# A change to a kernel

A Trainium2 kernel in Tile. Each change is traced through the code before it is run; then its result is given, and at the end why.

## The inputs

From the reference program:

~~~python
D_MODEL = 1024
BATCH = 1
SEQ = 1024
DEPTH = 2
DEC_BATCH = 8
DEC_SEQ = 16
PAST_LEN = 256
CHUNK = 64
N_A_LAYERS = max(1, DEPTH // 2)
N_B_LAYERS = DEPTH - N_A_LAYERS
HEAD_DIM = 64
FOX_HEADS = D_MODEL // HEAD_DIM
SWA_Q_HEADS = D_MODEL // HEAD_DIM
SWA_KV_HEADS = SWA_Q_HEADS // 4
SWA_GROUP = SWA_Q_HEADS // SWA_KV_HEADS
WINDOW = 128
WIN_CHUNKS = WINDOW // CHUNK
Q_BLOCK = 128
D_FF = -(-(8 * D_MODEL) // (3 * 256)) * 256
PLE_DIM = 256
EPS = 1e-6
SCALE = HEAD_DIM ** -0.5
kernel_name = 'yoco_fox_swa_sink_streaming_step'
_drawn_inputs = setup_inputs
def setup_inputs(seed: int = 0) -> dict:
    key = jax.random.key(seed)
    it = iter(jax.random.split(key, 40))
    f32 = jnp.float32
    D = D_MODEL
    def nrm(shape, scale=1.0):
        return jax.random.normal(next(it), shape, f32) * scale
    def gain(shape):
        return 1.0 + 0.02 * nrm(shape)
    swa_buf = min(WINDOW, PAST_LEN)
    return {
        'x_prompt': nrm((BATCH, SEQ, D)),
        'x_sample': nrm((DEC_BATCH, DEC_SEQ, D)),
        'cache_fox_k': nrm((N_A_LAYERS, DEC_BATCH, PAST_LEN, FOX_HEADS, HEAD_DIM)),
        'cache_fox_v': nrm((N_A_LAYERS, DEC_BATCH, PAST_LEN, FOX_HEADS, HEAD_DIM)),
        'cache_fox_logf': jax.nn.log_sigmoid(4.0 + nrm((N_A_LAYERS, DEC_BATCH, PAST_LEN, FOX_HEADS))),
        'cache_swa_k': nrm((DEC_BATCH, swa_buf, SWA_KV_HEADS, HEAD_DIM)),
        'cache_swa_v': nrm((DEC_BATCH, swa_buf, SWA_KV_HEADS, HEAD_DIM)),
        'p_prompt': nrm((DEPTH, BATCH, SEQ, PLE_DIM)),
        'p_sample': nrm((DEPTH, DEC_BATCH, DEC_SEQ, PLE_DIM)),
        'norm_mix_pre': gain((DEPTH, D)),
        'norm_mix_post': gain((DEPTH, D)),
        'norm_ffn_pre': gain((DEPTH, D)),
        'norm_ffn_post': gain((DEPTH, D)),
        'fox_w_in': nrm((N_A_LAYERS, D, 3 * FOX_HEADS * HEAD_DIM + FOX_HEADS), D ** -0.5),
        'fox_b_f': jnp.linspace(1.0, 6.0, FOX_HEADS, dtype=f32)[None, :] + 0.01 * nrm((N_A_LAYERS, FOX_HEADS)),
        'fox_w_out': nrm((N_A_LAYERS, FOX_HEADS * HEAD_DIM, D), (FOX_HEADS * HEAD_DIM) ** -0.5),
        'swa_w_q': nrm((N_B_LAYERS, D, SWA_Q_HEADS * HEAD_DIM), D ** -0.5),
        'swa_sinks': nrm((N_B_LAYERS, SWA_Q_HEADS), 0.5),
        'swa_w_out': nrm((N_B_LAYERS, SWA_Q_HEADS * HEAD_DIM, D), (SWA_Q_HEADS * HEAD_DIM) ** -0.5),
        'kv_norm': gain((D,)),
        'swa_w_kv': nrm((D, 2 * SWA_KV_HEADS * HEAD_DIM), D ** -0.5),
        'ffn_w_gate': nrm((DEPTH, D, D_FF), D ** -0.5),
        'ffn_w_up': nrm((DEPTH, D, D_FF), D ** -0.5),
        'ffn_w_down': nrm((DEPTH, D_FF, D), D_FF ** -0.5),
        'ple_norm': gain((DEPTH, D)),
        'ple_w_gate': nrm((DEPTH, D, D), D ** -0.5),
        'ple_b_gate': nrm((DEPTH, D), 0.02),
        'ple_w_proj': nrm((DEPTH, PLE_DIM, D), PLE_DIM ** -0.5),
    }
def setup_inputs(seed=0):
    import zlib
    import numpy as np
    out = dict(_drawn_inputs(seed))
    spreads = {}
    factors = {'norm_ffn_pre': 2.679,
     'norm_ffn_post': 3.822,
     'swa_sinks': 48.658,
     'kv_norm': 23.084,
     'ple_norm': 200.0,
     'ple_b_gate': 200.0}
    for name, (base, spread) in spreads.items():
        noise = np.random.default_rng([zlib.crc32(name.encode()), seed]).standard_normal(out[name].shape)
        drawn = base * np.exp(spread * noise) if base else spread * noise
        out[name] = __import__('jax').numpy.asarray(drawn.astype(out[name].dtype))
    for name, factor in factors.items():
        out[name] = (out[name] * factor).astype(out[name].dtype)
    return out
~~~

## The kernel

This version passes the check below. Parts that the changes do not touch are left out, as marked.

~~~python
from contextlib import ExitStack
import numpy as np
import concourse.bass as bass
import concourse.tile as tile
from concourse import mybir
from concourse._compat import with_exitstack
F32 = mybir.dt.float32
F32R = mybir.dt.float32r
I32 = mybir.dt.int32
AF = mybir.ActivationFunctionType
ALU = mybir.AluOpType
MULT, ADD, SUB, MIN = ALU.mult, ALU.add, ALU.subtract, ALU.min
P = 128
D = 1024
KT = 8
SEQ = 1024
T = 1152
C = 384
NC3 = 3
H = 16
HD = 64
NB = 8
FFT = 22
BIG = 1e30
EPS = 1e-6
# ... lines 26 to 31 stand in the diff
def tile_kernel(ctx: ExitStack, tc: tile.TileContext, i, o, upto=99):
    nc = tc.nc
# ... lines 34 to 50 stand in the diff
    pp_d = dr.tile([2, D, T], F32, name="pp_d")
    h_d = dr.tile([D, T], F32, name="h_d")
    q2_d = dr.tile([D, T], F32, name="q2_d")
# ... lines 54 to 61 stand in the diff
    def round_r(eng, out, in_):
        if eng == "a":
            nc.scalar.copy(out, in_)
        elif eng == "v":
            nc.vector.tensor_copy(out, in_)
        else:
            nc.gpsimd.tensor_scalar(out, in_, 1.0, 1.0, op0=MULT, op1=MULT)
# ... lines 69 to 76 stand in the diff
            n = src.shape[-1]
            raw = wp.tile([P, 1024], F32, name="wraw", tag="wraw", bufs=2)
            nc.sync.dma_start(raw[:, :n], src)
            if gain is not None:
                k0, nk = gain[1], gain[2]
# ... lines 82 to 89 stand in the diff
        def get(self, k):
            while len(self.done) < min(len(self.specs), k + 1 + self.ahead):
                self.load(len(self.done))
            return self.done[k]
    def units(ap, gain=None):
        return [(ap[u], None if gain is None else (gain[0], *gain[1](u))) for u in range(ap.shape[0])]
    def mm3(ps, w, a, first, last):
        nc.tensor.matmul(ps, w[0], a[0], start=first, stop=False)
        nc.tensor.matmul(ps, w[0], a[1], start=False, stop=False)
        nc.tensor.matmul(ps, w[1], a[0], start=False, stop=last)
    def feat(ps, unit, a, nk=KT):
        hi = unit[0].rearrange("p (k c) -> p k c", c=P)
        lo = unit[1].rearrange("p (k c) -> p k c", c=P)
        for k in range(nk):
            mm3(ps, (hi[:, k, :], lo[:, k, :]), (a[0][:, k, :], a[1][:, k, :]),
                k == 0, k == nk - 1)
    def stats(src):
        acc = tp.tile([P, C], F32, name="acc", tag="acc", bufs=1)
        for k in range(KT):
            if k == 0:
                nc.scalar.activation(acc, src[:, k, :], AF.Square)
                continue
            sq = tp.tile([P, C], F32, name="sq", tag="sq", bufs=2)
# ... lines 113 to 118 stand in the diff
                             start=True, stop=True)
        v = tp.tile([R3, P], F32, name="rv", tag="rv", bufs=2)
        t = tp.tile([R3, P], F32, name="rt", tag="rt", bufs=2)
        y = tp.tile([R3, P], F32, name="ry", tag="ry", bufs=2)
        nc.vector.tensor_scalar(v, ps[:R3, :P], 1.0 / D, EPS, op0=MULT, op1=ADD)
        nc.vector.tensor_scalar(t.bitcast(I32), v.bitcast(I32), 1, None, op0=ALU.logical_shift_right)
        nc.vector.tensor_scalar(y.bitcast(I32), t.bitcast(I32), -1.0, RSQRT_MAGIC, op0=MULT, op1=ADD)
        for _ in range(3):
# ... lines 127 to 132 stand in the diff
                             start=j == 0, stop=j == 2)
        r = tp.tile([P, C], F32, name="rr", tag="rr", bufs=2)
        nc.scalar.copy(r, pr[:, :C])
        return r
    def normed(src, r, g):
        hi, lo = act_slot(F32R, "ahi"), act_slot(F32R, "alo")
        for k in range(KT):
            tmp = tp.tile([P, C], F32, name="tmp", tag="tmp", bufs=2)
            if g is None:
                nc.vector.tensor_tensor(tmp, src[:, k, :], r, MULT)
            else:
                nc.vector.scalar_tensor_tensor(tmp, src[:, k, :], gains[:, g, k:k + 1], r, MULT, MULT)
            round_r("a", hi[:, k, :], tmp)
            low_part(lo[:, k, :], tmp, hi[:, k, :])
        return hi, lo
# ... lines 148 to 158 left out
    def fm(dram, c):
        return dram[:, c * C:(c + 1) * C].rearrange("(k p) t -> p k t", p=P)
    def residual(y, r, g, hsrc, c):
        hv = fm(hsrc, c)
        for k in range(KT):
            st = tp.tile([P, C], F32, name="st", tag="st", bufs=2)
# ... lines 165 to 179 stand in the diff
        xt = act_slot(F32, "x")
        for k in range(0, KT, 2):
            dmaq[(k // 2) % 2].dma_start(xt[:, k:k + 2, :], fm(xT, c)[:, k:k + 2, :])
        return xt
    def ple_project(l, pw, c):
        praw, w2 = pw
        cs = slice(c * C, (c + 1) * C)
        phl = tp.tile([P, 2, 2, C], F32R, name="phl", tag="phl")
        round_r("a", phl[:, 0], praw[:, :, cs])
        low_part(phl[:, 1], praw[:, :, cs], phl[:, 0])
        for f in range(KT):
            fs = slice(f * P, (f + 1) * P)
            ps = psmm.tile([P, 512], F32, name="ps", tag="mm")
            for k, w in enumerate(w2):
                mm3(ps[:, :C], (w[0][:, fs], w[1][:, fs]), (phl[:, 0, k], phl[:, 1, k]),
                    k == 0, k == 1)
# ... lines 196 to 213 stand in the diff
    Wv = Weights(units(i["w_va"]) + units(i["w_vb"]) + units(i["w_vc"]))
# ... lines 215 to 220 stand in the diff
            for k in range(KT):
                if us[k // 2] is None:
                    us[k // 2] = Wv.get(4 * piece + k // 2)
                hi, lo = us[k // 2]
                ws = slice((k % 2) * n, (k % 2 + 1) * n)
                nc.tensor.matmul(ps[:, :n], ahi[:, k, ts], hi[:, ws], start=k == 0, stop=False)
                nc.tensor.matmul(ps[:, :n], ahi[:, k, ts], lo[:, ws], start=False, stop=False)
                nc.tensor.matmul(ps[:, :n], alo[:, k, ts], hi[:, ws], start=False, stop=k == KT - 1)
            ev = tp.tile([P, C], F32, name="ev", tag="ev", bufs=4)
# ... lines 230 to 234 left out
        if piece == 0:
# ... lines 236 to 245 left out
            nc.vector.tensor_tensor(s_, s_, e_, MULT)
            nc.vector.tensor_tensor(t_, s_, s_, MULT)
            nc.vector.tensor_scalar(e_, t_, 2.0 / 17, None, op0=MULT)
            for n_ in (15, 13, 11, 9, 7, 5, 3):
                nc.vector.scalar_tensor_tensor(e_, e_, 2.0 / n_, t_, ADD, MULT)
# ... lines 251 to 256 stand in the diff
            for half in range(2):
                ps = psmm.tile([P, 512], F32, name="ps", tag="mm")
                lo_t, hi_t = half * 512, half * 512 + 512
                blks = [j for j in range(NB) if j * P < hi_t]
                for j in blks:
                    t0 = max(lo_t, j * P)
# ... lines 263 to 273 left out
            nc.vector.tensor_tensor(nlf, lf[:, 8, :].unsqueeze(1).to_broadcast([P, 8, H]),
                                    bd.unsqueeze(2).to_broadcast([P, 8, H]), MULT)
            ps = psmm.tile([P, 512], F32, name="ps", tag="mm")
            nc.tensor.matmul(ps[:, :272], clf[:, 0, :], tri[:, :272], start=True, stop=False)
            nc.tensor.matmul(ps[:, 128:272], clf[:, 1, :], tri[:, :144], start=False, stop=False)
            nc.tensor.matmul(ps[:, 256:272], nlf.rearrange("p b h -> p (b h)"), tri16, start=False, stop=True)
# ... lines 280 to 301 stand in the diff
    pT = ph.enter_context(tc.tile_pool(name="pT", bufs=2, space=PSUM))
    pV = ph.enter_context(tc.tile_pool(name="pV", bufs=1, space=PSUM))
    cmask = tp.tile([P, P], F32, name="cmask", tag="cmask")
    nc.sync.dma_start(cmask, i["cmask"])
    oc = [act_slot(F32, "oc") for _ in range(NC3)]
    def split_dup(src_rows, name):
        raw = wp.tile([P, SEQ], F32, name=name, tag="wraw", bufs=2)
# ... lines 309 to 338 left out
            vn = tp.tile([16, 512], F32, name="vn", tag="vn", bufs=1)
            nc.sync.dma_start(vn, v_o[SEQ + b * 16:SEQ + (b + 1) * 16, g * 512:(g + 1) * 512])
            kc = tp.tile([P, 4, 256], F32, name="kc", tag="kc", bufs=1)
            nc.sync.dma_start(kc, i["ckT"][b, g * 512:(g + 1) * 512, :].rearrange("(k p) t -> p k t", p=P))
            vc = tp.tile([P, 2, 512], F32, name="vc", tag="vc", bufs=1)
# ... lines 344 to 382 left out
    def prep(hp):
        aux = ap_.tile([P, 3, SEQ], F32, name="aux", tag="act")
        vp = aux[:, 2, :].rearrange("p (j c) -> p j c", c=P)
        nc.sync.dma_start(vp, v_o[:SEQ, hp * P:(hp + 1) * P].rearrange("(j p) c -> p j c", p=P))
        st, FB, FD = [], [], []
        for e in range(2):
            h = 2 * hp + e
            rows = slice(h * HD, (h + 1) * HD)
            s = ap_.tile([P, 3, SEQ], F32R, name="qk", tag="act")
            raw = split_dup(q_d[rows, :SEQ], "qraw")
            round_r("p", s[:, 0, :], raw)
            nc.vector.tensor_tensor(s[HD:, 0, :], raw[HD:, :], s[HD:, 0, :].bitcast(F32), SUB)
            raw = split_dup(kT_o[rows, :SEQ], "kraw")
            round_r("p", s[:, 1, :], raw)
            low_part(s[:, 2, :], raw, s[:, 1, :])
            st.append(s)
            fb = tp.tile([P, SEQ], F32, name="FB", tag="FB", bufs=4)
            nc.sync.dma_start(fb, f_d[h:h + 1, :].to_broadcast([P, SEQ]))
            fd = aux[:, e, :].rearrange("p (j k) -> p j k", k=P)
            nc.gpsimd.tensor_tensor(fd, fb.rearrange("p (j k) -> p j k", k=P),
                                    cmask.unsqueeze(1).to_broadcast([P, NB, P]), ADD)
# ... lines 404 to 410 stand in the diff
            nxt = prep(hp + 1)
        for m in range(4):
# ... lines 413 to 424 stand in the diff
                        ps = pS.tile([P, 512], F32, name="S", tag="S")
                        wm = max(w, 256)
                        for part in (1, 2):
                            nc.tensor.matmul(ps[:, :wm], s[:, 0, qb * P:(qb + 1) * P], s[:, part, k0:k0 + wm],
                                             start=part == 1, stop=part == 2)
                        last = k0 + w == nk
# ... lines 431 to 437 left out
                            mo = tp.tile([P, 1], F32, name="mn", tag="mn", bufs=8)
# ... lines 439 to 448 left out
                        pt = pT.tile([P, 512], F32, name="pT", tag="T")
# ... lines 450 to 457 left out
            pv = pV.tile([P, 512], F32, name="pV", tag="V")
# ... lines 459 to 476 left out
    def layer_tail(l, oc):
        nonlocal tp, psmm, psst
        ph = ExitStack()
        tp = ph.enter_context(tc.tile_pool(name=f"tpt{l}", bufs=1))
        psmm = ph.enter_context(tc.tile_pool(name=f"mmt{l}", bufs=6, space=PSUM))
        psst = ph.enter_context(tc.tile_pool(name=f"stt{l}", bufs=2, space=PSUM))
        hprev = xT if l == 0 else h_d
        def split_o(c):
            hi, lo = act_slot(F32R, "ohi"), act_slot(F32R, "olo")
            for k in range(KT):
                round_r("a", hi[:, k, :], oc[c][:, k, :])
# ... lines 488 to 496 stand in the diff
        oa = [split_o(c) for c in range(NC3)]
        mix = [None] * NC3
        a = [None] * NC3
        def out_body(f, c, w, last):
            if mix[c] is None:
                mix[c] = act_slot(F32, "mix")
# ... lines 503 to 515 stand in the diff
                specs += [(i["w_gate"][l, f], None), (i["w_up"][l, f], None)]
            specs += [(i["w_down"][l, f], None) for f in (2 * g, 2 * g + 1)]
        W = Weights(specs, ahead=1)
        NG = FFT // 2
        y = [None] * NC3
        b = [None] * NC3
        for g in range(NG):
            u0 = 6 * g
# ... lines 524 to 534 stand in the diff
                hi = tp.tile([P, C], F32R, name="hhi", tag="hhi", bufs=6)
                lo = tp.tile([P, C], F32R, name="hlo", tag="hlo", bufs=6)
                with tc.high_priority(offset=HP):
                    nc.vector.tensor_tensor(hf, sil, pu[:, :C], MULT)
# ... lines 539 to 544 stand in the diff
                wd = [W.get(u0 + 4), W.get(u0 + 5)]
                for f in range(KT):
                    fs = slice(f * P, (f + 1) * P)
                    ps = psmm.tile([P, 512], F32, name="pd", tag="mm")
                    for fi in range(2):
                        mm3(ps[:, :C], (wd[fi][0][:, fs], wd[fi][1][:, fs]), hid[fi, c], fi == 0, fi == 1)
                    if g == 0:
                        nc.scalar.copy(y[c][:, f, :], ps[:, :C])
# ... lines 553 to 567 stand in the diff
                for fi, c in order:
                    gu(fi, c)
                for c in range(NC3):
                    down(c)
        def ple_body(f, c, w, last):
            fs, cs = slice(f * P, (f + 1) * P), slice(c * C, (c + 1) * C)
# ... lines 574 to 579 stand in the diff
            nc.vector.tensor_tensor(gt, gt, pp, MULT)
# ... lines 581 to 611 stand in the diff
            for e in range(2):
                kd = tp.tile([P, C], F32, name="kd", tag="hlo", bufs=6)
                er = slice(e * HD, (e + 1) * HD)
                nc.scalar.copy(kd[:HD, :], ps[er, :C])
                nc.vector.tensor_copy(kd[HD:, :], ps[er, :C])
                kv = 2 * u + e
                round_r("a", Ks[c][:, kv, 0, :], kd)
                low_part(Ks[c][:, kv, 1, :], kd, Ks[c][:, kv, 0, :])
        for blk in range(3):
            ts = slice(blk * P, (blk + 1) * P)
            ps = psmm.tile([P, 512], F32, name="ps", tag="mm")
            for k in range(KT):
                hi, lo = W.get(2 + k // 4)
                ws = slice((k % 4) * 256, (k % 4 + 1) * 256)
# ... lines 626 to 647 stand in the diff
    nc.vector.tensor_scalar(nsk, sk, -1.0, None, op0=MULT)
    skr = tp.tile([P, 2], F32, name="skr", tag="skr")
    nc.sync.dma_start(skr, i["sink_rows"])
    nskr = tp.tile([P, 2], F32, name="nskr", tag="nskr")
    nc.vector.tensor_scalar(nskr, skr, -1.0, None, op0=MULT)
    hm = tp.tile([P, P], F32, name="hm", tag="hm")
    nc.sync.dma_start(hm, i["hm"])
    sel = tp.tile([P, 64], F32, name="sel", tag="sel")
# ... lines 656 to 745 stand in the diff
        nc.vector.memset(z, 0.0)
# ... lines 747 to 753 stand in the diff
        nc.sync.dma_start(zf[:HD, :, 0:16], q2v[:HD, :, bt])
        nc.sync.dma_start(zf[HD:, :, 16:32], q2v[HD:, :, bt])
        kc = tp.tile([P, 2, 144], F32, name="kc", tag="kc", bufs=2)
        nc.sync.dma_start(kc[:, :, :128], i["sckT"][b].rearrange("(u p) t -> p u t", p=P))
        nc.sync.dma_start(kc[:, :, 128:], k2v[:, :, bt])
        vc = tp.tile([P, 256], F32, name="vc", tag="vc", bufs=2)
        nc.sync.dma_start(vc, i["scvf"][b])
        vn = tp.tile([16, 256], F32, name="vn", tag="vn", bufs=2)
        nc.sync.dma_start(vn, sv_o[SEQ + b * 16:SEQ + (b + 1) * 16, :])
# ... lines 763 to 773 stand in the diff
            pts = tp.tile([P, 256], F32, name="pts", tag="pts", bufs=2)
            nc.vector.tensor_copy(pts[:, :P], pt[:, :P])
            nc.scalar.copy(pts[:16, P:256], pt[:16, P:256])
            pv = pV.tile([P, 512], F32, name="sV", tag="V")
# ... lines 778 to 783 stand in the diff
            nc.sync.dma_start(fm(yT, c), oc[c])
        return
    ph, _ = layer_tail(1, oc)
    ph.close()
# ... lines 788 to 856 left out
    yT, kT, v, lf, skT, sv = (np.asarray(g[n]) for n in ("yT", "kT", "v", "logf", "skT", "sv"))
    y = yT.T
    k = kT.T
    sk = skT.T
# ... lines 861 to 884 left out
~~~

## The check

Each version is built for the chip and then run in the instruction-level simulator with its race detector on. The run must end, and the outputs must be finite and agree with the reference within bounds. A version can fail by a data race, a semaphore race, a deadlock, NaN or inf, wrong values, a read of memory that it has not written, or a refusal by the build. The simulator fills memory that was never written with NaN and refuses most reads of bytes that still belong to an earlier tile. Tile gives a tile its slot at its first write; tiles of one tag take their slots in the order in which the code first writes them, while other ready work may be reordered; a deadlock over slots is found when the kernel is built.

## Change 1, to the kernel above

~~~diff
--- before.py
+++ after.py
@@ -26,6 +26,12 @@
 RSQRT_MAGIC = float(0x5F3759DF)
 ROUND_MAGIC = 12582912.0
 HP = 1000
+def serpentine_order(keep):
+    rest = 8 - keep
+    loads = list(range(8)) + list(range(rest - 1, -1, -1)) + list(range(keep, 8))
+    back = [8 + rest - 1 - f if f < rest else f for f in range(8)]
+    third = [back[f] if f < keep else 8 + rest + f - keep for f in range(8)]
+    return loads, [list(range(8)), back, third]
 (G_MIX0, G_MIX1, G_POST0, G_POST1, G_FFN0, G_FFN1, G_FPOST0, G_FPOST1,
  G_PLE0, G_PLE1, G_KV, B_PLE0, B_PLE1) = range(13)
 @with_exitstack
@@ -34,17 +40,14 @@
     PSUM = bass.MemoryType.PSUM
     cp = ctx.enter_context(tc.tile_pool(name="cp", bufs=1))
     dr = ctx.enter_context(tc.tile_pool(name="dr", bufs=1, space=bass.MemoryType.DRAM))
-    wp = ctx.enter_context(tc.tile_pool(name="wp", bufs=6))
+    wp = ctx.enter_context(tc.tile_pool(name="wp", bufs=3))
     ap_ = ctx.enter_context(tc.tile_pool(name="ap", bufs=9))
     def const(name, shape):
         t = cp.tile(shape, F32, name=name, tag=name)
         nc.sync.dma_start(t, i[name])
         return t
-    gains = const("gains", [P, 13, KT])
-    ident = const("ident", [P, P])
     ones = cp.tile([P, P], F32, name="ones", tag="ones")
     nc.vector.memset(ones, 1.0)
-    row32 = const("row32", [P, 3, P])
     q_d = dr.tile([D, T], F32, name="q_d")
     f_d = dr.tile([H, SEQ], F32, name="f_d")
     fs_d = dr.tile([P, 272], F32, name="fs_d")
@@ -54,8 +57,6 @@
     xT, yT = i["xT"], o["yT"]
     kT_o, v_o, logf_o = o["kT"], o["v"], o["logf"]
     skT_o, sv_o = o["skT"], o["sv"]
-    nc.sync.dma_start(o["sck"], i["swa_ck"])
-    nc.sync.dma_start(o["scv"], i["swa_cv"])
     dmaq = [nc.sync, nc.scalar]
     def act_slot(dt, name):
         return ap_.tile([P, KT, C], dt, name=name, tag="act")
@@ -69,8 +70,8 @@
     def low_part(out, x, hi):
         nc.vector.tensor_tensor(out, x, hi.bitcast(F32), SUB)
     class Weights:
-        def __init__(self, specs, eng="a", ahead=2, gain=None):
-            self.specs, self.eng, self.ahead, self.gain = specs, eng, ahead, gain
+        def __init__(self, specs, eng="a", ahead=2, sets=2):
+            self.specs, self.eng, self.ahead, self.sets = specs, eng, ahead, sets
             self.done = []
         def load(self, k):
             src, gain = self.specs[k]
@@ -82,8 +83,9 @@
                 r3 = raw[:, :n].rearrange("p (k c) -> p k c", k=nk)
                 g = gains[:, gain[0], k0:k0 + nk].unsqueeze(2).to_broadcast([P, nk, n // nk])
                 nc.vector.tensor_tensor(r3, r3, g, MULT)
-            hi = wp.tile([P, 1024], F32R, name="whi", tag="whi")
-            lo = wp.tile([P, 1024], F32R, name="wlo", tag="wlo")
+            t = k % self.sets
+            hi = wp.tile([P, 1024], F32R, name="whi", tag=f"whi{t}")
+            lo = wp.tile([P, 1024], F32R, name="wlo", tag=f"wlo{t}")
             round_r(self.eng, hi[:, :n], raw[:, :n])
             low_part(lo[:, :n], raw[:, :n], hi[:, :n])
             self.done.append((hi, lo))
@@ -113,6 +115,7 @@
             nc.scalar.activation(sq, src[:, k, :], AF.Square)
             nc.vector.tensor_tensor(acc, acc, sq, ADD)
         R3 = 3 * 32
+        yield
         ps = psst.tile([P, 512], F32, name="pstat", tag="st")
         for j in range(3):
             nc.tensor.matmul(ps[32 * j:32 * j + 32, :P], ones[:, :32], acc[:, j * P:(j + 1) * P],
@@ -127,6 +130,7 @@
             nc.vector.tensor_tensor(t, y, y, MULT)
             nc.vector.scalar_tensor_tensor(t, t, -0.5, v, MULT, MULT)
             nc.vector.scalar_tensor_tensor(y, t, 1.5, y, ADD, MULT)
+        yield
         pr = psst.tile([P, 512], F32, name="prms", tag="st")
         for j in range(3):
             nc.tensor.matmul(pr[:, j * P:(j + 1) * P], row32[:R3, j, :], y,
@@ -165,15 +169,30 @@
             nc.sync.dma_start(st, hv[:, k, :])
             nc.vector.scalar_tensor_tensor(y[:, k, :], y[:, k, :], gains[:, g, k:k + 1], r, MULT, MULT)
             nc.vector.tensor_tensor(y[:, k, :], y[:, k, :], st, ADD)
+    class Chains:
+        def __init__(self):
+            self.live = []
+        def add(self, gen):
+            next(gen)
+            self.live.append(gen)
+        def tick(self):
+            for gen in list(self.live):
+                if next(gen, gen) is gen:
+                    self.live.remove(gen)
+        def until(self, ready):
+            while not ready():
+                self.tick()
+    chains = Chains()
     ph = ExitStack()
     tp = ph.enter_context(tc.tile_pool(name="tp1", bufs=1))
     psmm = ph.enter_context(tc.tile_pool(name="mm1", bufs=6, space=PSUM))
     psst = ph.enter_context(tc.tile_pool(name="st1", bufs=2, space=PSUM))
+    def p_load(l, praw, c):
+        cs = slice(c * C, (c + 1) * C)
+        nc.sync.dma_start(praw[:, :, cs], i["pT"][l][:, cs].rearrange("(k p) t -> p k t", p=P))
     def ple_load(l):
         praw = ap_.tile([P, 2, T], F32, name="praw", tag="act")
-        for c in range(NC3):
-            cs = slice(c * C, (c + 1) * C)
-            nc.sync.dma_start(praw[:, :, cs], i["pT"][l][:, cs].rearrange("(k p) t -> p k t", p=P))
+        p_load(l, praw, 0)
         W = Weights(units(i["w_pp"][l]), ahead=0)
         return praw, (W.get(0), W.get(1))
     def x_load(c):
@@ -196,18 +215,34 @@
             ev = tp.tile([P, C], F32, name="ev", tag="ev", bufs=4)
             nc.scalar.copy(ev, ps[:, :C])
             nc.sync.dma_start(pp_d[l][fs, cs], ev)
+            if f % 3 == 2:
+                with tc.high_priority(offset=HP):
+                    chains.tick()
     a = [None] * NC3
     pw = ple_load(0)
-    x0 = [x_load(c) for c in range(NC3)]
+    x0 = [x_load(0)]
+    gains = const("gains", [P, 13, KT])
+    row32 = const("row32", [P, 3, P])
+    p_load(0, pw[0], 1)
+    p_load(0, pw[0], 2)
+    x0 += [x_load(1), x_load(2)]
+    ident = const("ident", [P, P])
+    def first_norm(c):
+        r = yield from stats(x0[c])
+        a[c] = normed(x0[c], r, G_MIX0)
+    with tc.high_priority(offset=HP):
+        chains.add(first_norm(0))
     ple_project(0, pw, 0)
-    a[0] = normed(x0[0], stats(x0[0]), G_MIX0)
     ple_project(0, pw, 1)
+    chains.add(first_norm(1))
     ple_project(0, pw, 2)
-    a[1] = normed(x0[1], stats(x0[1]), G_MIX0)
     pw = ple_load(1)
-    for c in range(NC3):
+    p_load(1, pw[0], 1)
+    p_load(1, pw[0], 2)
+    ple_project(1, pw, 0)
+    chains.add(first_norm(2))
+    for c in range(1, NC3):
         ple_project(1, pw, c)
-    a[2] = normed(x0[2], stats(x0[2]), G_MIX0)
     bf = tp.tile([P, H], F32, name="bf", tag="bf")
     nc.sync.dma_start(bf, i["b_f"].to_broadcast([P, H]))
     lf = tp.tile([P, 9, H], F32, name="lf", tag="lf")
@@ -215,6 +250,7 @@
     for piece, (n, col) in enumerate(((272, 0), (384, 256), (384, 640))):
         us = [Wv.get(4 * piece + u) if u < 3 else None for u in range(4)]
         for blk in range(9):
+            chains.until(lambda: a[blk // 3] is not None)
             ahi, alo = a[blk // 3]
             ts = slice((blk % 3) * P, (blk % 3 + 1) * P)
             ps = psmm.tile([P, 512], F32, name="ps", tag="mm")
@@ -251,6 +287,7 @@
             nc.vector.scalar_tensor_tensor(e_, e_, 2.0, s_, ADD, MULT)
             nc.vector.tensor_tensor(lf, m_, e_, SUB)
             nc.sync.dma_start(logf_o.rearrange("(b p) h -> p b h", p=P), lf)
+        if piece == 1:
             tri = tp.tile([P, 1024], F32, name="tri", tag="tri")
             nc.sync.dma_start(tri, i["tri"])
             fsb = tp.tile([H, SEQ], F32, name="fsb", tag="fsb")
@@ -280,22 +317,7 @@
             fs = tp.tile([P, 272], F32, name="fs", tag="fs")
             nc.scalar.copy(fs, ps[:, :272])
             nc.sync.dma_start(fs_d, fs)
-    Wqk = Weights(units(i["w_qk"]))
-    for u in range(16):
-        for c in range(NC3):
-            ps = psmm.tile([P, 512], F32, name="ps", tag="mm")
-            feat(ps[:, :C], Wqk.get(u), a[c])
-            ev = tp.tile([P, C], F32, name="ev", tag="ev", bufs=4)
-            rows = slice((u // 2) * P, (u // 2 + 1) * P)
-            if u % 2 == 0:
-                nc.scalar.copy(ev, ps[:, :C])
-                nc.sync.dma_start(kT_o[rows, c * C:(c + 1) * C], ev)
-            else:
-                nc.scalar.activation(ev, ps[:, :C], AF.Copy, scale=-(HD ** -0.5))
-                nc.sync.dma_start(q_d[rows, c * C:(c + 1) * C], ev)
     ph.close()
-    if upto < 1:
-        return
     ph = ExitStack()
     tp = ph.enter_context(tc.tile_pool(name="tp2", bufs=1))
     pS = ph.enter_context(tc.tile_pool(name="pS", bufs=5, space=PSUM))
@@ -404,7 +426,24 @@
             FB.append(fb)
             FD.append(fd)
         return vp, st, FB, FD
-    nxt = prep(0)
+    Wqk = Weights(units(i["w_qk"]))
+    for u in range(16):
+        if u == 15:
+            nxt = prep(0)
+        for c in range(NC3):
+            ps = pS.tile([P, 512], F32, name="ps", tag="S")
+            feat(ps[:, :C], Wqk.get(u), a[c])
+            ev = tp.tile([P, C], F32, name="ev", tag="kc" if (3 * u + c) % 2 else "vc", bufs=1)
+            rows = slice((u // 2) * P, (u // 2 + 1) * P)
+            if u % 2 == 0:
+                nc.scalar.copy(ev, ps[:, :C])
+                nc.sync.dma_start(kT_o[rows, c * C:(c + 1) * C], ev)
+            else:
+                nc.scalar.activation(ev, ps[:, :C], AF.Copy, scale=-(HD ** -0.5))
+                nc.sync.dma_start(q_d[rows, c * C:(c + 1) * C], ev)
+    if upto < 1:
+        ph.close()
+        return
     for hp in range(8):
         vp, st, FB, FD = nxt
         if hp < 7:
@@ -413,12 +452,12 @@
             PT = []
             for e in range(2):
                 s = st[e]
-                pt_sb = [wp.tile([P, 4, 256], F32, name="PT", tag="wlo") for _ in range(1 + m // 2)]
+                pt_sb = [wp.tile([P, 4, 256], F32, name="PT", tag=f"wlo{e}") for _ in range(1 + m // 2)]
                 PT.append(pt_sb)
                 for qi in range(2):
                     qb = 2 * m + qi
                     nk = (qb + 1) * P
-                    tt = wp.tile([P, SEQ], F32, name="tt", tag="whi")
+                    tt = wp.tile([P, SEQ], F32, name="tt", tag=f"whi{qi}")
                     mn = None
                     for k0 in range(0, nk, 512):
                         w = min(512, nk - k0)
@@ -488,9 +527,8 @@
                 low_part(lo[:, k, :], oc[c][:, k, :], hi[:, k, :])
             return hi, lo
         def serpentine(ws, body):
-            order = list(range(KT)) + [1, 0] + [6, 7]
-            W = Weights([(ws[f], None) for f in order], ahead=1)
-            at = [list(range(KT)), [9, 8] + list(range(2, KT)), [9, 8, 2, 3, 4, 5, 10, 11]]
+            loads, at = serpentine_order(6)
+            W = Weights([(ws[f], None) for f in loads], ahead=1)
             for c in range(NC3):
                 for f in (range(KT) if c != 1 else reversed(range(KT))):
                     body(f, c, W.get(at[c][f]), (f == KT - 1) if c != 1 else (f == 0))
@@ -503,13 +541,24 @@
             ps = psmm.tile([P, 512], F32, name="ps", tag="mm")
             feat(ps[:, :C], w, oa[c])
             nc.scalar.copy(mix[c][:, f, :], ps[:, :C])
+            chains.tick()
             if last:
-                r = stats(mix[c])
-                residual(mix[c], r, G_POST0 + l, hprev, c)
-                nc.sync.dma_start(fm(h_d, c), mix[c])
-                r = stats(mix[c])
-                a[c] = normed(mix[c], r, G_FFN0 + l)
+                chains.add(after_mix(c))
+        def after_mix(c):
+            r = yield from stats(mix[c])
+            residual(mix[c], r, G_POST0 + l, hprev, c)
+            nc.sync.dma_start(fm(h_d, c), mix[c])
+            r = yield from stats(mix[c])
+            a[c] = normed(mix[c], r, G_FFN0 + l)
+        def after_ffn(c):
+            r = yield from stats(y[c])
+            residual(y[c], r, G_FPOST0 + l, h_d, c)
+            r = yield from stats(y[c])
+            b[c] = normed(y[c], r, G_PLE0 + l)
         serpentine(i["w_out"][l], out_body)
+        if l == 0:
+            nc.sync.dma_start(o["sck"], i["swa_ck"])
+            nc.sync.dma_start(o["scv"], i["swa_cv"])
         specs = []
         for g in range(FFT // 2):
             for f in (2 * g, 2 * g + 1):
@@ -524,11 +573,13 @@
             hid = {}
             def gu(fi, c):
                 wg, wu = W.get(u0 + 2 * fi), W.get(u0 + 2 * fi + 1)
+                chains.until(lambda: a[c] is not None)
                 pg = psmm.tile([P, 512], F32, name="pg", tag="mm")
                 feat(pg[:, :C], wg, a[c])
                 sil = tp.tile([P, C], F32, name="sil", tag="sil", bufs=2)
                 with tc.high_priority(offset=HP):
                     nc.scalar.activation(sil, pg[:, :C], AF.Silu)
+                chains.tick()
                 pu = psmm.tile([P, 512], F32, name="pu", tag="mm")
                 feat(pu[:, :C], wu, a[c])
                 hf = tp.tile([P, C], F32, name="hf", tag="hf", bufs=2)
@@ -539,6 +590,7 @@
                     round_r("a", hi, hf)
                     low_part(lo, hf, hi)
                 hid[fi, c] = (hi, lo)
+                chains.tick()
             def down(c):
                 if g == 0:
                     y[c] = act_slot(F32, "y")
@@ -553,15 +605,14 @@
                     else:
                         with tc.high_priority(offset=HP):
                             nc.vector.tensor_tensor(y[c][:, f, :], y[c][:, f, :], ps[:, :C], ADD)
+                    if f % 4 == 3:
+                        chains.tick()
             if g == NG - 1:
                 for c in range(NC3):
                     gu(0, c)
                     gu(1, c)
                     down(c)
-                    r = stats(y[c])
-                    residual(y[c], r, G_FPOST0 + l, h_d, c)
-                    r = stats(y[c])
-                    b[c] = normed(y[c], r, G_PLE0 + l)
+                    chains.add(after_ffn(c))
             else:
                 order = [(fi, c) for c in range(NC3) for fi in range(2)] if g == 0 else \
                         [(fi, c) for fi in range(2) for c in range(NC3)]
@@ -574,6 +625,7 @@
             pp = tp.tile([P, C], F32, name="pp", tag="hhi", bufs=6)
             nc.sync.dma_start(pp, pp_d[l][fs, cs])
             ps = psmm.tile([P, 512], F32, name="ps", tag="mm")
+            chains.until(lambda: b[c] is not None)
             feat(ps[:, :C], w, b[c])
             gt = tp.tile([P, C], F32, name="gt", tag="hlo", bufs=6)
             nc.scalar.activation(gt, ps[:, :C], AF.Sigmoid, bias=gains[:, B_PLE0 + l, f:f + 1])
@@ -581,31 +633,30 @@
             nc.vector.tensor_tensor(y[c][:, f, :], y[c][:, f, :], gt, ADD)
             if l == 1:
                 nc.sync.dma_start(yT[fs, cs], y[c][:, f, :])
-            elif last:
+            chains.tick()
+            if l == 0 and last:
                 nc.sync.dma_start(fm(h_d, c), y[c])
-                if upto >= 4:
-                    r = stats(y[c])
-                    a2.append(normed(y[c], r, None))
-        a2 = []
+                chains.add(after_ple(c))
+        def after_ple(c):
+            r = yield from stats(y[c])
+            a2[c] = normed(y[c], r, None)
+        a2 = [None] * NC3
         serpentine(i["w_pg"][l], ple_body)
         return ph, a2
     ph, a = layer_tail(0, oc)
-    if upto < 4:
-        ph.close()
-        for c in range(NC3):
-            t = act_slot(F32, "dbg")
-            nc.sync.dma_start(t, fm(h_d, c))
-            nc.sync.dma_start(fm(yT, c), t)
-        return
-    spec = units(i["w_k2"], (G_KV, lambda u: (0, 8))) + units(i["w_v2"], (G_KV, lambda u: (4 * u, 4))) \
-        + units(i["w_q2"], (G_MIX1, lambda u: (0, 8)))
+    q_loads, q_at = serpentine_order(3)
+    w_q = units(i["w_q2"], (G_MIX1, lambda u: (0, 8)))
+    spec = units(i["w_k2"], (G_KV, lambda u: (0, 8))) + units(i["w_v2"], (G_KV, lambda u: (4 * u, 4)))
     W = Weights(spec, ahead=2)
+    Wq = Weights([w_q[u] for u in q_loads], ahead=1, sets=1)
     Ks = [ap_.tile([P, 4, 2, C], F32R, name="Ks", tag="act") for _ in range(NC3)]
     for c in range(NC3):
         cs = slice(c * C, (c + 1) * C)
         for u in range(2):
+            chains.until(lambda: a[c] is not None)
             ps = psmm.tile([P, 512], F32, name="ps", tag="mm")
             feat(ps[:, :C], W.get(u), a[c])
+            chains.tick()
             ev = tp.tile([P, C], F32, name="ev", tag="hhi", bufs=6)
             nc.scalar.copy(ev, ps[:, :C])
             nc.sync.dma_start(skT_o[u * P:(u + 1) * P, cs], ev)
@@ -626,22 +677,16 @@
                 nc.tensor.matmul(ps[:, :256], a[c][0][:, k, ts], hi[:, ws], start=k == 0, stop=False)
                 nc.tensor.matmul(ps[:, :256], a[c][0][:, k, ts], lo[:, ws], start=False, stop=False)
                 nc.tensor.matmul(ps[:, :256], a[c][1][:, k, ts], hi[:, ws], start=False, stop=k == KT - 1)
+            chains.tick()
             ev = tp.tile([P, C], F32, name="ev", tag="hhi", bufs=6)
             nc.scalar.copy(ev[:, :256], ps[:, :256])
             nc.sync.dma_start(sv_o[c * C + blk * P:c * C + (blk + 1) * P, :], ev[:, :256])
-    for u in range(KT):
-        for c in range(NC3):
-            ps = psmm.tile([P, 512], F32, name="ps", tag="mm")
-            feat(ps[:, :C], W.get(4 + u), a[c])
-            ev = tp.tile([P, C], F32, name="ev", tag="hhi", bufs=6)
-            nc.scalar.activation(ev, ps[:, :C], AF.Copy, scale=-(HD ** -0.5))
-            nc.sync.dma_start(q2_d[u * P:(u + 1) * P, c * C:(c + 1) * C], ev)
     ph.close()
     ph = ExitStack()
     tp = ph.enter_context(tc.tile_pool(name="tp8", bufs=1))
-    pS = ph.enter_context(tc.tile_pool(name="pS8", bufs=4, space=PSUM))
+    pS = ph.enter_context(tc.tile_pool(name="pS8", bufs=5, space=PSUM))
     pT = ph.enter_context(tc.tile_pool(name="pT8", bufs=2, space=PSUM))
-    pV = ph.enter_context(tc.tile_pool(name="pV8", bufs=2, space=PSUM))
+    pV = ph.enter_context(tc.tile_pool(name="pV8", bufs=1, space=PSUM))
     sk = tp.tile([P, H], F32, name="sk", tag="sk")
     nc.sync.dma_start(sk, i["sinks"].to_broadcast([P, H]))
     nsk = tp.tile([P, H], F32, name="nsk", tag="nsk")
@@ -656,90 +701,25 @@
     nc.sync.dma_start(sel, i["sel"])
     sab = tp.tile([P, 2, 144], F32, name="sab", tag="sab")
     nc.sync.dma_start(sab, i["sab"].rearrange("u p k -> p u k"))
-    Vs = ap_.tile([P, NB, 256], F32, name="Vs", tag="act")
-    nc.sync.dma_start(Vs, sv_o[:SEQ, :].rearrange("(j p) c -> p j c", p=P))
-    oc = [act_slot(F32, "oc") for _ in range(NC3)]
-    def softmax_sink(tt, w, mn, sink_col):
-        l = tp.tile([P, 1], F32, name="l", tag="l", bufs=6)
-        es = tp.tile([P, 1], F32, name="es", tag="es", bufs=6)
-        nc.scalar.activation(tt, tt, AF.Exp, bias=mn, scale=-1.0, accum_out=l)
-        nc.scalar.activation(es, sink_col, AF.Exp, bias=mn, scale=1.0)
+    oc = [None] * NC3
+    Vs = [None] * NC3
+    def load_v(c):
+        if Vs[c] is None:
+            Vs[c] = tp.tile([P, 3, 256], F32, name="Vs", tag="Vs", bufs=3)
+            nc.sync.dma_start(Vs[c], sv_o[c * C:(c + 1) * C, :].rearrange("(j p) c -> p j c", p=P))
+    def queries(npass, c):
+        for u in (range(KT) if npass != 1 else reversed(range(KT))):
+            ps = pS.tile([P, 512], F32, name="ps", tag="S")
+            feat(ps[:, :C], Wq.get(q_at[npass][u]), a[c])
+            ev = tp.tile([P, C], F32, name="ev", tag="ev", bufs=2)
+            nc.scalar.activation(ev, ps[:, :C], AF.Copy, scale=-(HD ** -0.5))
+            nc.sync.dma_start(q2_d[u * P:(u + 1) * P, c * C:(c + 1) * C], ev)
+    def sink_norm(l, mn, sink, w):
+        es = tp.tile([P, w], F32, name="es", tag="es", bufs=4)
+        nc.vector.tensor_tensor(es, sink, mn, ADD)
+        nc.scalar.activation(es, es, AF.Exp)
         nc.vector.tensor_tensor(l, l, es, ADD)
         nc.vector.reciprocal(l, l)
-        return l
-    for c in range(NC3):
-        blocks = [n for n in range(3 * c, 3 * c + 3) if n < NB]
-        for u in range(2):
-            Qs = ap_.tile([P, 8, C], F32R, name="Qs", tag="act")
-            AB = []
-            for e in range(2):
-                ab = tp.tile([P, 4, 256], F32, name="ab", tag="ab", bufs=2)
-                nc.sync.dma_start(ab, i["ab"][2 * u + e].rearrange("g p k -> p g k"))
-                AB.append(ab)
-                for g0 in range(0, 4, 2):
-                    raw = wp.tile([P, 2, C], F32, name="q2raw", tag="wraw", bufs=2)
-                    qv = q2_d[u * 512 + g0 * P:u * 512 + (g0 + 2) * P, c * C:(c + 1) * C].rearrange(
-                        "(g p) t -> p g t", p=P)[e * HD:(e + 1) * HD]
-                    nc.sync.dma_start(raw[:HD], qv)
-                    nc.sync.dma_start(raw[HD:], qv)
-                    qs = Qs[:, e * 4 + g0:e * 4 + g0 + 2, :]
-                    round_r("p", qs, raw)
-                    nc.vector.tensor_tensor(qs[HD:], raw[HD:], qs[HD:].bitcast(F32), SUB)
-            for n in blocks:
-                nw = P if n == 0 else 256
-                PT = []
-                qo = (n % 3) * P
-                for e in range(2):
-                    kv = 2 * u + e
-                    pt_sb = tp.tile([P, 2, 512], F32, name="PT", tag="PT", bufs=3)
-                    PT.append(pt_sb)
-                    for g in range(4):
-                        hd = 4 * kv + g
-                        lq = Qs[:, e * 4 + g, qo:qo + P]
-                        ps = pS.tile([P, 512], F32, name="S", tag="S")
-                        tt = tp.tile([P, 256], F32, name="tt", tag="tt", bufs=4)
-                        if n % 3 == 0:
-                            segs = [(0, Ks[c], 0, 0)] if n == 0 else \
-                                [(0, Ks[c - 1], P, P), (256, Ks[c], 0, 0)]
-                        else:
-                            segs = [(0, Ks[c], qo - P, 0)]
-                        for (p0, kt, k0, _) in segs:
-                            for part in range(2):
-                                nc.tensor.matmul(ps[:, p0:p0 + 256], lq, kt[:, kv, part, k0:k0 + 256],
-                                                 start=part == 0 and p0 == 0,
-                                                 stop=part == 1 and p0 == segs[-1][0])
-                        if n == 0:
-                            cols = [(0, P, 0, P)]
-                        elif n % 3 == 0:
-                            cols = [(P, P, 0, 0), (256, P, P, P)]
-                        else:
-                            cols = [(0, 256, 0, 0)]
-                        mn = nsk[:, hd:hd + 1]
-                        for (p0, w, t0, a0) in cols:
-                            mo = tp.tile([P, 1], F32, name="mn", tag="mn", bufs=8)
-                            nc.vector.tensor_tensor_reduce(
-                                out=tt[:, t0:t0 + w], in0=ps[:, p0:p0 + w], in1=AB[e][:, g, a0:a0 + w],
-                                scale=1.0, scalar=mn, op0=ADD, op1=MIN, accum_out=mo)
-                            mn = mo
-                        l = softmax_sink(tt[:, :nw], nw, mn, sk[:, hd:hd + 1])
-                        nc.gpsimd.tensor_scalar(tt[:, :nw], tt[:, :nw], l, 1.0, op0=MULT, op1=MULT)
-                        pt = pT.tile([P, 512], F32, name="pT", tag="T")
-                        for j in range(nw // P):
-                            nc.tensor.transpose(pt[:, j * P:(j + 1) * P], tt[:, j * P:(j + 1) * P], ident)
-                        dst = pt_sb[:, :nw // P, g * P:(g + 1) * P]
-                        src = pt[:, :nw].rearrange("p (j q) -> p j q", q=P)
-                        if g % 2:
-                            nc.vector.tensor_copy(dst, src)
-                        else:
-                            nc.scalar.copy(dst, src)
-                pv = pV.tile([P, 512], F32, name="pV", tag="V")
-                nj = nw // P
-                for j in range(nj):
-                    for e in range(2):
-                        kv = 2 * u + e
-                        nc.tensor.matmul(pv[e * HD:(e + 1) * HD, :], Vs[:, n - nj + 1 + j, kv * HD:(kv + 1) * HD],
-                                         PT[e][:, j, :], start=j == 0, stop=j == nj - 1)
-                nc.scalar.copy(oc[c][:, u * 4:u * 4 + 4, qo:qo + P], pv.rearrange("p (g q) -> p g q", q=P))
     qz = []
     for n_ in range(2):
         z = tp.tile([P, 2, 4, 32], F32, name=f"qz{n_}", tag=f"qz{n_}")
@@ -747,7 +727,7 @@
         qz.append(z)
     q2v = q2_d[:, SEQ:T].rearrange("(k p) t -> p k t", p=P)
     k2v = skT_o[:, SEQ:T].rearrange("(u p) t -> p u t", p=P)
-    for b in range(8):
+    def swa_sample(b):
         z = qz[b % 2]
         bt = slice(b * 16, (b + 1) * 16)
         zf = z.rearrange("p u g t -> p (u g) t")
@@ -763,11 +743,13 @@
         for u in range(2):
             ps = pS.tile([P, 512], F32, name="sS", tag="S")
             nc.tensor.matmul(ps[:, :144], z[:, u].rearrange("p g t -> p (g t)"), kc[:, u, :], start=True, stop=True)
-            mn = tp.tile([P, 1], F32, name="mn", tag="mn", bufs=8)
-            tt = tp.tile([P, 256], F32, name="tt", tag="tt", bufs=4)
+            mn = tp.tile([P, 1], F32, name="mns", tag="mns", bufs=4)
+            tt = tp.tile([P, 144], F32, name="tts", tag="tts", bufs=3)
             nc.vector.tensor_tensor_reduce(out=tt[:, :144], in0=ps[:, :144], in1=sab[:, u, :], scale=1.0,
                                            scalar=nskr[:, u:u + 1], op0=ADD, op1=MIN, accum_out=mn)
-            l = softmax_sink(tt[:, :144], 144, mn, skr[:, u:u + 1])
+            l = tp.tile([P, 1], F32, name="ls", tag="ls", bufs=4)
+            nc.scalar.activation(tt[:, :144], tt[:, :144], AF.Exp, bias=mn, scale=-1.0, accum_out=l)
+            sink_norm(l, mn, skr[:, u:u + 1], 1)
             pt = pT.tile([P, 512], F32, name="sT", tag="T")
             nc.tensor.transpose(pt[:, :P], tt[:, :P], ident)
             nc.tensor.transpose(pt[:16, P:256], tt[:, P:144], ident)
@@ -778,6 +760,95 @@
             nc.tensor.matmul(pv[:, :P], pts[:, :P], vc[:, u * P:(u + 1) * P], start=True, stop=False)
             nc.tensor.matmul(pv[:, :P], pts[:16, P:256], vn[:, u * P:(u + 1) * P], start=False, stop=True)
             heads_out(pv[:, :P], l, oc[2][:, u * 4:u * 4 + 4, 256 + b * 16:256 + (b + 1) * 16])
+    def swa(c, u):
+        load_v(max(c - 1, 0))
+        load_v(c)
+        if oc[c] is None:
+            oc[c] = act_slot(F32, "oc")
+        blocks = [n for n in range(3 * c, 3 * c + 3) if n < NB]
+        Qs = ap_.tile([P, 8, C], F32R, name="Qs", tag="act")
+        AB = []
+        for e in range(2):
+            ab = tp.tile([P, 4, 256], F32, name="ab", tag="ab", bufs=2)
+            nc.sync.dma_start(ab, i["ab"][2 * u + e].rearrange("g p k -> p g k"))
+            AB.append(ab)
+            for g0 in range(0, 4, 2):
+                raw = wp.tile([P, 2, C], F32, name="q2raw", tag="wraw", bufs=2)
+                qv = q2_d[u * 512 + g0 * P:u * 512 + (g0 + 2) * P, c * C:(c + 1) * C].rearrange(
+                    "(g p) t -> p g t", p=P)[e * HD:(e + 1) * HD]
+                nc.sync.dma_start(raw[:HD], qv)
+                nc.sync.dma_start(raw[HD:], qv)
+                qs = Qs[:, e * 4 + g0:e * 4 + g0 + 2, :]
+                round_r("p", qs, raw)
+                nc.vector.tensor_tensor(qs[HD:], raw[HD:], qs[HD:].bitcast(F32), SUB)
+        for n in blocks:
+            nw = P if n == 0 else 256
+            PT = []
+            qo = (n % 3) * P
+            for e in range(2):
+                kv = 2 * u + e
+                pt_sb = wp.tile([P, 2, 512], F32, name="PT", tag="wlo1")
+                PT.append(pt_sb)
+                tt = wp.tile([P, 4, 256], F32, name="tt", tag="whi1")
+                mn = tp.tile([P, 4], F32, name="mn", tag="mn", bufs=6)
+                l = tp.tile([P, 4], F32, name="l", tag="l", bufs=6)
+                if n % 3:
+                    segs, cols = [(0, Ks[c], qo - P)], [(0, 256, 0)]
+                elif n == 0:
+                    segs, cols = [(0, Ks[c], 0)], [(0, P, P)]
+                else:
+                    segs, cols = [(0, Ks[c - 1], P), (256, Ks[c], 0)], [(P, P, 0), (256, P, P)]
+                for g in range(4):
+                    lq = Qs[:, e * 4 + g, qo:qo + P]
+                    ps = pS.tile([P, 512], F32, name="S", tag="S")
+                    for (p0, kt, k0) in segs:
+                        for part in range(2):
+                            nc.tensor.matmul(ps[:, p0:p0 + 256], lq, kt[:, kv, part, k0:k0 + 256],
+                                             start=part == 0 and p0 == 0,
+                                             stop=part == 1 and p0 == segs[-1][0])
+                    m_in = nsk[:, 4 * kv + g:4 * kv + g + 1]
+                    t0 = 0
+                    for (p0, w, a0) in cols:
+                        last = p0 == cols[-1][0]
+                        m_out = mn[:, g:g + 1] if last else tp.tile([P, 1], F32, name="mp", tag="mp", bufs=4)
+                        nc.vector.tensor_tensor_reduce(
+                            out=tt[:, g, t0:t0 + w], in0=ps[:, p0:p0 + w], in1=AB[e][:, g, a0:a0 + w],
+                            scale=1.0, scalar=m_in, op0=ADD, op1=MIN, accum_out=m_out)
+                        m_in = m_out
+                        t0 += w
+                    nc.scalar.activation(tt[:, g, :nw], tt[:, g, :nw], AF.Exp, bias=mn[:, g:g + 1], scale=-1.0,
+                                         accum_out=l[:, g:g + 1])
+                sink_norm(l, mn, sk[:, 4 * kv:4 * kv + 4], 4)
+                for g in range(4):
+                    nc.gpsimd.tensor_scalar(tt[:, g, :nw], tt[:, g, :nw], l[:, g:g + 1], 1.0, op0=MULT, op1=MULT)
+                for j in range(nw // P):
+                    pt = pT.tile([P, 512], F32, name="pT", tag="T")
+                    for g in range(4):
+                        nc.tensor.transpose(pt[:, g * P:(g + 1) * P], tt[:, g, j * P:(j + 1) * P], ident)
+                    if j:
+                        nc.vector.tensor_copy(pt_sb[:, j, :], pt)
+                    else:
+                        nc.scalar.copy(pt_sb[:, j, :], pt)
+            pv = pV.tile([P, 512], F32, name="pV", tag="V")
+            nj = nw // P
+            for j in range(nj):
+                kb = n - nj + 1 + j
+                for e in range(2):
+                    kv = 2 * u + e
+                    nc.tensor.matmul(pv[e * HD:(e + 1) * HD, :], Vs[kb // 3][:, kb % 3, kv * HD:(kv + 1) * HD],
+                                     PT[e][:, j, :], start=j == 0, stop=j == nj - 1)
+            nc.scalar.copy(oc[c][:, u * 4:u * 4 + 4, qo:qo + P], pv.rearrange("p (g q) -> p g q", q=P))
+            done[0] += 1
+            if done[0] % 2 == 0:
+                swa_sample(done[0] // 2 - 1)
+    done = [0]
+    order = (2, 0, 1)
+    queries(0, order[0])
+    for npass, c in enumerate(order):
+        if npass < 2:
+            queries(npass + 1, order[npass + 1])
+        for u in ((0, 1) if npass != 1 else (1, 0)):
+            swa(c, u)
     ph.close()
     if upto < 6:
         for c in range(NC3):
~~~

### Trace

**Step 1, hunks in order.**
- `serpentine_order` is new and gives a load list and three index maps.
- `wp` goes from bufs 6 to 3; `Weights` splits its tags into `whi{t}`/`wlo{t}` with `t = k % self.sets`.
- `gains`, `row32`, `ident` and the `sck`/`scv` copies move.
- `stats` becomes a generator with two yields; class `Chains` advances such generators.
- `ple_load` loads chunk 0 only, and `p_load` loads the rest.
- The `tri` work moves to `piece == 1`.
- The `Wqk` loop moves into phase 2, on PSUM tag `S`, with `ev` under tags `kc`/`vc`.
- `PT` and `tt` take tags `wlo{e}` and `whi{qi}`.
- The tail defers its norms into `after_mix`, `after_ffn` and `after_ple`.
- The second attention is rewritten: `queries`, `swa`, `swa_sample`, chunk order (2, 0, 1), PSUM pools 5+2+1.

**Step 2, `serpentine_order`.**
keep=6: rest=2, loads = 0..7,1,0,6,7; back = [9,8,2..7]; third = [9,8,2,3,4,5,10,11]. These are exactly the old lists.
keep=3: rest=5, loads = 0..7,4,3,2,1,0,3,4,5,6,7, 18 in all. back = [12,11,10,9,8,5,6,7]; loads[12]=0 and loads[8]=4, so they match. third = [12,11,10,13..17]; loads[13]=3 and loads[17]=7, so they match.

**Step 3, slots of the split tags, keep=6.**
Even loads 0,2,4 fill three slots, and 6 takes the slot of 0. Load 8 needs 2, 4 or 6 to retire; 6 is last used at c=1, f=6, before 8 is used at f=1. Odd load 9 follows 7, which ends at c=1, f=7. Load 10 follows 8 or 2, which end at c=2, f=1 and f=2, before f=6. Load 11 follows 9, 3 or 5. No weight waits on its own user.
FFN: the last group holds units 60..65 at once, which is 60,62,64 and 61,63,65: three per tag exactly. At g=0, load 6 follows unit 0, whose `gu` calls have all been written by then.
`Wv`: piece 0 holds 0..3 with 4 and 5 prefetched, again three and three. Piece 1 prefetches through 8: 4,6,8 on tag 0. It fits.

**Step 4, `Wq` with sets=1.**
Pass 0 ends with 5,6,7 held and load 8 queued. Pass 1 runs backwards, so 7 retires first. At f=0, `get(12)` writes load 13, whose hi tile needs 10, 11 or 12 to retire in `queries(2, 1)`, after `swa(2, ...)` in the code. Can this block `swa(2)`? Load 13 keeps one of two `wraw` slots; `q2raw` cycles through the other. `PT` and `tt` use `wlo1`/`whi1`, not tag 0. The queries of pass 2 begin with 12, already loaded. No cycle forms. `W`'s four loads sit two per tag and end before `ph.close()`.

**Step 5, chains and `acc` with bufs=1.**
Could a second chain write `acc` while the first still waits between its yields? `first_norm(0)` needs two ticks and gets them at f=2 and f=5 of `ple_project(0, pw, 0)`. `first_norm(1)` and `(2)` each get a project of their own. `after_mix` needs four ticks and the next chunk gives eight. `after_ffn(0)` gets four from two `gu` calls before the next add. `after_ffn(2)` gets its four from `ple_body` f=0..3, before `after_ple(0)` is added at f=7. `after_ple(2)` gets its two from the k2 loop. Never two together. `next(gen, gen) is gen` removes a finished generator, and `live` is copied first.
`until` cannot spin for ever: each awaited `a[c]` or `b[c]` has had its chain added earlier. `a2` is returned as a list that the chain fills later; the k2 loop has `chains.until(lambda: a[c] is not None)`. All chains end inside their own `tp`.

**Step 6, names and moved reads.**
`gains` and `row32` are assigned before `first_norm(0)`. `ple_load(0)` runs earlier, but its specs carry gain None, so `gains` is not touched. `ident` precedes every transpose. Chunks 1 and 2 of `praw` are loaded before `ple_project` reads them, for both layers. `tri` at piece 1 uses `lf`, written at piece 0; `f_d` is still written before `prep`.

**Step 7, `Wqk` in phase 2.**
At u=15 `prep(0)` reads rows 0..127 of `kT_o` (u=0) and `q_d` (u=1), already written. Its `act` tiles are one `aux` and two `qk`; with six for `a` that is nine of nine. Later two preps (6) and `oc` (3) again make nine. `ev` is 1536 bytes in tags of 4096 bytes. PSUM is 5+2+1 = 8 banks. `PT` takes at most two per `wlo{e}` tag per m and is freed by that m's `pv`. Lines 344 to 382 are left out, so their tags cannot be checked.

**Step 8, `act` slots in the tail and after.**
k2 loop: `a[0]`, `a[1]` (4), `Ks[0]`, `Ks[1]` (2), `y[2]` (1), `a[2]` (2) make nine, then `y[2]` retires and `Ks[2]` enters. Attention: the first two query passes free `a[2]` and `a[0]`, leaving `Ks` (3) and `a[1]` (2), so `oc[2]` and three `Qs` fit. In the tail, six `oa` plus `mix[0]` and `mix[1]` make eight at most before `oa[0]` retires; `b[c]` takes what `a[c]` frees.

**Step 9, `swa` arithmetic.**
n=6: segs are `Ks[1]` 128:384 at 0 and `Ks[2]` 0:256 at 256. Columns 128:256 are block 5, 256:384 block 6, in bias columns 0 and 128. Right. n=7: `Ks[2]` from 0, columns 0:256 are blocks 6 and 7. n=0: column 0, bias from 128. The second segment never starts a group; the first start cleared the bank's bits, so it overwrites, as the Trainium skill's PSUM page has it.
The sink: `es = exp(sink + mn)`, the same as the old bias form. Each `l[:, g]` is written by its own `accum_out` before `sink_norm`. Four transposes fill 512 columns in g order, matching `pt_sb[:, j, :]`.
V: n=3 reads kb 2 and 3, `Vs[0][:, 2]` and `Vs[1][:, 0]`; `load_v(max(c - 1, 0))` and `load_v(c)` supply both. Three tiles, three slots. The two e halves write partitions 0-63 and 64-127, separate quadrants.

**Step 10, samples.**
Blocks number 2+2 for c=2, 6 for c=0, 6 for c=1: 16, so `done[0] // 2 - 1` runs 0..7. Sample 0 comes after `swa(2, 0)`; `queries(0, 2)` has written all of `q2_d[:, SEQ:T]`, and `oc[2]` exists. `[P, 144]` covers every slice. The body of `heads_out` is left out. One `V` bank serialises users, but none waits on a later holder.

**Step 11, space and engines.**
`wp` holds twelve weight slots as before. `tp8` drops `PT` (12 KiB) and `tt` (4 KiB), while `Vs` (9 KiB) and `ev` (3 KiB) enter. GpSimd touches only SBUF; matmul widths stay within one bank.

**Step 12, weighing.**
No fault was found. The riskiest new access is load 13 of `Wq`, held across `swa(2)`; it is closed by `tag="whi1"`/`"wlo1"` in `swa` and the second `wraw` slot. What remains is unseen lines and scheduler slot order. The forecast is a pass.

Verdict before the run: it passes the check (chance of passing: 81 in 100).

### Result

The version passed the check.

## Why change 1 passed

A near version deadlocked:

~~~text
DeadlockException: Deadlock detected!
Tile ab_18191 (needed by I-18192, InstDMACopy from kernel.py::766) is waiting for a slot of tag 'ab' (without tag= or offset=, a tile's tag is its name) of pool 'tp8' (bufs=2); all of that tag's slots are held by ab_17881, ab_17893.
Tile kc_18932 (needed by I-18933, InstDMACopy from kernel.py::730) is waiting for a slot of tag 'kc' (without tag= or offset=, a tile's tag is its name) of pool 'tp8' (bufs=2); all of that tag's slots are held by kc_18131, kc_18441.
[cut]
~~~

From that version to this one (the hunks that bear on the fault; 2 others are left out):

~~~diff
--- before.py
+++ after.py
@@ -27,6 +27,10 @@
 ROUND_MAGIC = 12582912.0
 HP = 1000
-SERPENT = [0, 1, 2, 3, 4, 5, 6, 7, 1, 0, 6, 7]
-SERPENT_AT = [[0, 1, 2, 3, 4, 5, 6, 7], [9, 8, 2, 3, 4, 5, 6, 7], [9, 8, 2, 3, 4, 5, 10, 11]]
+def serpentine_order(keep):
+    rest = 8 - keep
+    loads = list(range(8)) + list(range(rest - 1, -1, -1)) + list(range(keep, 8))
+    back = [8 + rest - 1 - f if f < rest else f for f in range(8)]
+    third = [back[f] if f < keep else 8 + rest + f - keep for f in range(8)]
+    return loads, [list(range(8)), back, third]
 (G_MIX0, G_MIX1, G_POST0, G_POST1, G_FFN0, G_FFN1, G_FPOST0, G_FPOST1,
  G_PLE0, G_PLE1, G_KV, B_PLE0, B_PLE1) = range(13)
@@ -37,5 +41,5 @@
     cp = ctx.enter_context(tc.tile_pool(name="cp", bufs=1))
     dr = ctx.enter_context(tc.tile_pool(name="dr", bufs=1, space=bass.MemoryType.DRAM))
-    wp = ctx.enter_context(tc.tile_pool(name="wp", bufs=6))
+    wp = ctx.enter_context(tc.tile_pool(name="wp", bufs=3))
     ap_ = ctx.enter_context(tc.tile_pool(name="ap", bufs=9))
     def const(name, shape):
@@ -67,6 +71,6 @@
         nc.vector.tensor_tensor(out, x, hi.bitcast(F32), SUB)
     class Weights:
-        def __init__(self, specs, eng="a", ahead=2, gain=None):
-            self.specs, self.eng, self.ahead, self.gain = specs, eng, ahead, gain
+        def __init__(self, specs, eng="a", ahead=2, sets=2):
+            self.specs, self.eng, self.ahead, self.sets = specs, eng, ahead, sets
             self.done = []
         def load(self, k):
@@ -80,6 +84,7 @@
                 g = gains[:, gain[0], k0:k0 + nk].unsqueeze(2).to_broadcast([P, nk, n // nk])
                 nc.vector.tensor_tensor(r3, r3, g, MULT)
-            hi = wp.tile([P, 1024], F32R, name="whi", tag="whi")
-            lo = wp.tile([P, 1024], F32R, name="wlo", tag="wlo")
+            t = k % self.sets
+            hi = wp.tile([P, 1024], F32R, name="whi", tag=f"whi{t}")
+            lo = wp.tile([P, 1024], F32R, name="wlo", tag=f"wlo{t}")
             round_r(self.eng, hi[:, :n], raw[:, :n])
             low_part(lo[:, :n], raw[:, :n], hi[:, :n])
@@ -639,8 +645,9 @@
         return ph, a2
     ph, a = layer_tail(0, oc)
+    q_loads, q_at = serpentine_order(3)
     w_q = units(i["w_q2"], (G_MIX1, lambda u: (0, 8)))
-    spec = units(i["w_k2"], (G_KV, lambda u: (0, 8))) + units(i["w_v2"], (G_KV, lambda u: (4 * u, 4))) \
-        + [w_q[u] for u in SERPENT]
+    spec = units(i["w_k2"], (G_KV, lambda u: (0, 8))) + units(i["w_v2"], (G_KV, lambda u: (4 * u, 4)))
     W = Weights(spec, ahead=2)
+    Wq = Weights([w_q[u] for u in q_loads], ahead=1, sets=1)
     Ks = [ap_.tile([P, 4, 2, C], F32R, name="Ks", tag="act") for _ in range(NC3)]
     for c in range(NC3):
@@ -704,5 +711,5 @@
         for u in (range(KT) if npass != 1 else reversed(range(KT))):
             ps = pS.tile([P, 512], F32, name="ps", tag="S")
-            feat(ps[:, :C], W.get(4 + SERPENT_AT[npass][u]), a[c])
+            feat(ps[:, :C], Wq.get(q_at[npass][u]), a[c])
             ev = tp.tile([P, C], F32, name="ev", tag="ev", bufs=2)
             nc.scalar.activation(ev, ps[:, :C], AF.Copy, scale=-(HD ** -0.5))
@@ -781,7 +788,7 @@
             for e in range(2):
                 kv = 2 * u + e
-                pt_sb = wp.tile([P, 2, 512], F32, name="PT", tag="wlo")
+                pt_sb = wp.tile([P, 2, 512], F32, name="PT", tag="wlo1")
                 PT.append(pt_sb)
-                tt = wp.tile([P, 4, 256], F32, name="tt", tag="whi")
+                tt = wp.tile([P, 4, 256], F32, name="tt", tag="whi1")
                 mn = tp.tile([P, 4], F32, name="mn", tag="mn", bufs=6)
                 l = tp.tile([P, 4], F32, name="l", tag="l", bufs=6)
~~~

The place most likely to break is `swa(2, u)`, which is written while weights kept for `queries(2, 1)` still occupy slots. `Wq` uses `sets=1`, so its tiles sit only in `whi0`/`wlo0`, while `swa` takes `tag="whi1"` and `tag="wlo1"`. With `ahead=1`, pass 1 ends with loads 10, 11 and 12 resident and only load 13 waiting. Load 13 can pin one `wraw` slot, leaving the other for `q2raw`.

The near version put the queries in `W` with `ahead=2` and shared tags of six slots. After pass 1, query loads 9, 8, 2, 3, 4 and 5 filled all six slots, for use in pass 2. Loads 10 and 11 waited behind them with both `wraw` slots. `q2raw`, `tt` and `PT` of `swa(2, u)` then had nothing free. The pass-2 matmuls that would release the weights need tag `S` tiles written after those of `swa(2, u)`.

The message shows `ab` and `kc` waiting, each with both slots held, which fits stalled attention blocks and samples. The `wraw` and `whi`/`wlo` waits are likely in the cut part. The deciding rule, slots taken in code order within a tag, is the check's stated one.

On a chip. No chip run of this version is shown, and a pass in the simulator leaves that open.

The trace in hindsight. Step 4 decided it: it followed load 13, the second `wraw` slot and the separate tags, and the near version's deadlock fits that ring of waits. It did not say that `ahead=1` is what limits the waiting loads to one.

Step 3 has one false count: "Piece 1 prefetches through 8". `get(7)` in that piece runs the loop to ten loads, so it goes through 9. Odd loads 5, 7 and 9 then fill three slots, and the conclusion stands.

Steps 7 and 10 left `heads_out` and lines 344 to 382 open. The pass settles those doubts for the check only.

To carry over. When weights are kept across a later phase that borrows their pool tags, count the resident tiles plus every prefetched load waiting for a slot, including the staging slots those loads pin, against what the phase between needs.
